# A change to a kernel

A Trainium2 kernel in Tile. Each change is traced through the code before it is run; then its result is given, and at the end why.

## The inputs

From the reference program:

~~~python
D_MODEL = 1024
BATCH = 1
SEQ = 1024
DEPTH = 1
N_GROUPS = 4
GROUP_WIDTH = D_MODEL // N_GROUPS
D_MIX = N_GROUPS * GROUP_WIDTH
CONV_KERNEL = 31
MLA_HEADS = 4
MLA_NOPE = 64
MLA_ROPE = 32
MLA_V = GROUP_WIDTH // MLA_HEADS
MLA_Q_RANK = 192
MLA_KV_RANK = 128
ROPE_BASE = 10000.0
ATTN_BLOCK = 128
POOL_WINDOWS = (2, 4, 8, 16)
POOL_CH = GROUP_WIDTH // len(POOL_WINDOWS)
GMLP_HEADS = 4
GMLP_HEAD_DIM = GROUP_WIDTH // GMLP_HEADS
GMLP_CHUNK = 128
D_FF = 4 * D_MODEL
NORM_EPS = 1e-6
D_CONV_IN = 2 * GROUP_WIDTH
D_MLA_IN = MLA_Q_RANK + MLA_KV_RANK + MLA_ROPE
D_POOL_IN = GROUP_WIDTH
D_GMLP_IN = 2 * GROUP_WIDTH
D_IN = D_CONV_IN + D_MLA_IN + D_POOL_IN + D_GMLP_IN
kernel_name = "hybrid_parallel_head_group_trunk"
_drawn_inputs = setup_inputs
def setup_inputs(seed: int = 0) -> dict:
    key = jax.random.key(seed)
    ks = jax.random.split(key, 24)
    def normal(k, shape, scale):
        return jax.random.normal(k, shape, jnp.float32) * scale
    def gain(k, shape):
        return 1.0 + normal(k, shape, 0.05)
    positions = (jnp.arange(SEQ, dtype=jnp.int32)[None, :]
                 + jax.random.randint(ks[1], (BATCH, 1), 0, 1024, dtype=jnp.int32))
    return {
        'x': normal(ks[0], (BATCH, SEQ, D_MODEL), 1.0),
        'positions': positions,
        'mix_norm_g': gain(ks[2], (DEPTH, D_MODEL)),
        'w_in': normal(ks[3], (DEPTH, D_MODEL, D_IN), D_MODEL ** -0.5),
        'conv_dw_w': normal(ks[4], (DEPTH, CONV_KERNEL, GROUP_WIDTH), CONV_KERNEL ** -0.5),
        'conv_dw_b': normal(ks[5], (DEPTH, GROUP_WIDTH), 0.02),
        'conv_ln_g': gain(ks[6], (DEPTH, GROUP_WIDTH)),
        'conv_ln_b': normal(ks[7], (DEPTH, GROUP_WIDTH), 0.02),
        'conv_pw_w': normal(ks[8], (DEPTH, GROUP_WIDTH, GROUP_WIDTH), GROUP_WIDTH ** -0.5),
        'mla_q_norm_g': gain(ks[9], (DEPTH, MLA_Q_RANK)),
        'mla_w_uq': normal(ks[10], (DEPTH, MLA_Q_RANK, MLA_HEADS * (MLA_NOPE + MLA_ROPE)), MLA_Q_RANK ** -0.5),
        'mla_kv_norm_g': gain(ks[11], (DEPTH, MLA_KV_RANK)),
        'mla_w_ukv': normal(ks[12], (DEPTH, MLA_KV_RANK, MLA_HEADS * (MLA_NOPE + MLA_V)), MLA_KV_RANK ** -0.5),
        'pool_w': normal(ks[13], (DEPTH, len(POOL_WINDOWS), POOL_CH, POOL_CH), POOL_CH ** -0.5),
        'pool_scale': gain(ks[14], (DEPTH, GROUP_WIDTH)),
        'gmlp_norm_g': gain(ks[15], (DEPTH, GROUP_WIDTH)),
        'gmlp_ws': normal(ks[16], (DEPTH, GMLP_HEADS, GMLP_CHUNK, GMLP_CHUNK), GMLP_CHUNK ** -0.5),
        'gmlp_bs': 1.0 + normal(ks[17], (DEPTH, GMLP_HEADS, GMLP_CHUNK), 0.1),
        'group_norm_g': gain(ks[18], (DEPTH, N_GROUPS, GROUP_WIDTH)),
        'w_out': normal(ks[19], (DEPTH, D_MIX, D_MODEL), D_MIX ** -0.5),
        'ffn_norm_g': gain(ks[20], (DEPTH, D_MODEL)),
        'w_ff1': normal(ks[21], (DEPTH, D_MODEL, D_FF), D_MODEL ** -0.5),
        'w_ff2': normal(ks[22], (DEPTH, D_FF, D_MODEL), D_FF ** -0.5),
        'final_norm_g': gain(ks[23], (D_MODEL,)),
    }
def setup_inputs(seed=0):
    import zlib
    import numpy as np
    out = dict(_drawn_inputs(seed))
    spreads = {}
    factors = {'conv_dw_b': 3.403,
     'conv_ln_b': 7.512,
     'mla_q_norm_g': 2.918,
     'pool_scale': 3.129,
     'gmlp_norm_g': 5.846}
    for name, (base, spread) in spreads.items():
        noise = np.random.default_rng([zlib.crc32(name.encode()), seed]).standard_normal(out[name].shape)
        drawn = base * np.exp(spread * noise) if base else spread * noise
        out[name] = __import__('jax').numpy.asarray(drawn.astype(out[name].dtype))
    for name, factor in factors.items():
        out[name] = (out[name] * factor).astype(out[name].dtype)
    return out
~~~

## The kernel

This version passes the check below. Parts that the changes do not touch are left out, as marked.

~~~python
import math
import numpy as np
import concourse.bass as bass
from concourse import mybir
F32 = mybir.dt.float32
F32R = mybir.dt.float32r
BF16 = mybir.dt.bfloat16
I32 = mybir.dt.int32
AF = mybir.ActivationFunctionType
ALU = mybir.AluOpType
AX = mybir.AxisListType
P = 128
NW = 5
NRAW = 2
NB = 8
NM = 2
NPT = (7, 13)
NWARM = 16
T = 1024
NT = T // P
D = 1024
KD = D // P
FF = 4096
NFT = FF // P
GW = 256
CK = 31
NH = 4
EPS = 1e-6
NEG = -(2.0 ** 100)
QK_SCALE = 96 ** -0.5
WINDOWS = (2, 4, 8, 16)
TWO_PI = 2.0 * math.pi
# ... lines 33 to 35 left out
MAGIC = 1.5 * 2.0 ** 23
C_PS = 0
C_LNG = 2
C_LNB = 4
C_DWB = 6
C_QG0 = 8
C_G1 = 9
C_KVG = 10
C_GG = 11
C_BS = 19
C_INVF = 23
C_PHASE = 24
C_PHN = 25
C_SIGN = 26
C_INVW = 27
C_RC = 29
C_DWW = 61
C_MIXG = C_DWW + 2 * CK
C_FFNG = C_MIXG + KD
NCOL = C_FFNG + KD
def trunk_kernel(tc, a):
# ... lines 57 to 61 left out
    with (
        tc.tile_pool(name="sb", bufs=1) as sb,
        tc.tile_pool(name="ps", bufs=1, space=bass.MemoryType.PSUM) as ps,
        tc.tile_pool(name="hbm", bufs=1, space=bass.MemoryType.DRAM) as hbm,
    ):
        _trunk(tc, nc, act, dve, pool, pe, sb, ps, hbm, a)
def _trunk(tc, nc, act, dve, pool, pe, sb, ps, hbm, a):
    LO, HI = slice(0, 64), slice(64, 128)
    PASSES = ((0, 0), (0, 1), (1, 0))
    def const(shape, name, dt=F32):
        return sb.tile(shape, dt, tag=name, name=name)
    BUFS = {"A": 4, "H": 4, "B": NB, "O": 4, "P": 4, "K": 4, "V": 4, "Z": 4}
    def U(tag, name, shape, dt=F32):
        return sb.tile([P] + shape, dt, tag=tag, name=name, bufs=BUFS[tag])
    def pair(tag, name, shape):
        return [U(tag, name + "_h", shape, F32R), U(tag, name + "_l", shape, F32R)]
    class HL:
        def __init__(self, name):
            self.part = [wslot(name + x) for x in "hl"]
        def __getitem__(self, key):
            p, x, c = key
            return self.part[x][p, c]
    def wslot(name):
        return sb.tile([P, 1024], F32R, tag="w", name=name, bufs=2 * NW)
    def M(name, shape):
        return sb.tile([P] + shape, F32, tag="M", name=name, bufs=NM)
    def N(name):
        return sb.tile([P, 512], F32, tag="N", name=name, bufs=1)
    def small(n, name, bufs=2):
        return sb.tile([P, n], F32, tag=name, name=name, bufs=bufs)
    def X(name):
        return ps.tile([P, 1024], F32, tag="X", name=name, bufs=2)
    def W(name):
        return ps.tile([P, 512], F32, tag="W", name=name, bufs=2)
    def K(name):
        return ps.tile([P, 512], F32, tag="K", name=name, bufs=1)
    def O(name):
        return ps.tile([P, 512], F32, tag="O", name=name, bufs=1)
    def split(h, l, src):
        act.activation(h, src, AF.Copy)
        dve.tensor_sub(l, src, h.bitcast(F32))
    def split_scaled(h, l, src, col):
        act.activation(h, src, AF.Copy, scale=col)
        dve.scalar_tensor_tensor(l, src, col, h.bitcast(F32), ALU.mult, ALU.subtract)
    def load_raw(src, n, name):
        raw = sb.tile([P, 1024], F32, tag="raw", name=name, bufs=NRAW)
        nc.sync.dma_start(raw[:, :n], src)
        return raw
    def split_w(raw, n, name, col=None, sub=None):
        w = HL(name)
        if sub is not None and sub is not dve:
# ... lines 113 to 120 left out
        return w
    def load_w(src, n, name, col=None, sub=None):
        return split_w(load_raw(src, n, name + "_raw"), n, name, col, sub)
    def mm3(out, lhs, rhs, start, stop, more=False):
        for i, (x, y) in enumerate(PASSES):
            pe.matmul(out, lhs(x), rhs(y), start=start and i == 0, stop=stop and i == 2, skip_group_check=more)
    def power(out, ssq, n, name, scale, expo):
        ms = small(n, name + "_ms")
        pool.tensor_scalar(ms, ssq, scale, EPS, ALU.mult, ALU.add)
        pool.tensor_tensor(out, ms, expo[:, :n], ALU.pow)
    def rstd(ssq, n, name, scale=1.0):
        rs = small(n, name + "_rs")
        power(rs, ssq, n, name, scale, nhalf)
        return rs
# ... lines 135 to 161 left out
    def load_xT(hf, kk):
        xraw[hf, kk] = U("O", "xraw", [1024])
        nc.sync.dma_start(xraw[hf, kk], a["xT"][hf, kk])
    def split_xT(hf, kk):
        raw = xraw[hf, kk]
        xT[hf][kk] = pair("B", "xT%d%d" % (hf, kk), [2, 512])
        for j in range(2):
            split_scaled(xT[hf][kk][0][:, j, :], xT[hf][kk][1][:, j, :], raw[:, j * 512:(j + 1) * 512],
                         cols[:, C_MIXG + 2 * kk + j:C_MIXG + 2 * kk + j + 1])
    def xk(hf, k, y, lo=0, hi=512):
        return xT[hf][k // 2][y][:, k % 2, lo:hi]
    xin = []
    def load_x(t):
        xin.append(U("V", "xin", [D]))
        nc.sync.dma_start(xin[t], a["x"][t])
# ... lines 177 to 186 left out
    def zmm(b, w, hf, ks=range(KD)):
        for k in ks:
            mm3(b, lambda x: w[:, x, k * P:(k + 1) * P], lambda y: xk(hf, k, y), k == 0, k == KD - 1)
    ycv = [None, None]
    acc = [None, None]
    def conv_gate(i, hf, ba, bg):
        sl = slice(hf * 512, (hf + 1) * 512)
        th = M("th", [512])
        dve.tensor_mul(th, bg, rb[:, sl])
        dve.scalar_tensor_tensor(ycv[i][:, sl], ba, 0.5, rb[:, sl], ALU.mult, ALU.mult)
        act.activation(th, th, AF.Tanh, scale=0.5)
        dve.scalar_tensor_tensor(ycv[i][:, sl], th, 1.0, ycv[i][:, sl], ALU.add, ALU.mult)
    wraw, wcm = [], []
    for i in range(2):
        wraw.append(sb.tile([P, 1024], F32, tag="raw", name="wcm%d_raw" % i, bufs=NRAW))
# ... lines 202 to 255 left out
    def tap0(i, hf):
        if hf == 0:
            acc[i] = U("K", "acc%d" % i, [T])
        sl = slice(hf * 512, (hf + 1) * 512)
        act.activation(acc[i][:, sl], ycv[i][:, sl], AF.Identity,
                       scale=cols[:, C_DWW + i * CK + CK - 1:C_DWW + i * CK + CK], bias=cols[:, C_DWB + i:C_DWB + i + 1])
    def lag(i, k, hf):
        lo, hi = max(k, hf * 512), (hf + 1) * 512
        return cols[:, C_DWW + i * CK + CK - 1 - k:C_DWW + i * CK + CK - k], ycv[i][:, lo - k:hi - k], acc[i][:, lo:hi]
    def pool_taps(hf, n):
        for k in range(1, n + 1):
            c, ya, aa = lag(1, k, hf)
            tap = U("Z", "tap", [512])[:, :ya.shape[1]]
            act.activation(tap, ya, AF.Copy, scale=c)
            pool.tensor_tensor(aa, aa, tap, ALU.add)
    def conv_taps(hf, n):
        todo = [(0, k) for k in range(1, CK)]
        for j, k in enumerate(range(n + 1, CK)):
            todo.insert(2 * j + n + 1, (1, k))
        for i, k in todo:
            c, ya, aa = lag(i, k, hf)
            dve.scalar_tensor_tensor(aa, ya, c, aa, ALU.mult, ALU.add)
# ... lines 278 to 282 left out
    for i in range(2):
# ... lines 284 to 288 left out
        dve.tensor_mul(zp[i], b, rb)
    def addsh(dst, src, sh, rows):
        pool.tensor_tensor(dst[rows, sh:], src[rows, sh:], src[rows, :T - sh], ALU.add)
        pool.tensor_scalar(dst[rows, :sh], src[rows, :sh], 1.0, 0.0, ALU.mult, ALU.add)
    def window_out(win, i):
        rc = small(16, "rc16", 2)
        dve.tensor_mul(rc, win[:, 0:16], cols[:, C_RC + 16 * i:C_RC + 16 * (i + 1)])
        dve.tensor_sub(rc, rc, zp[i][:, 0:16])
        dve.scalar_tensor_tensor(zp[i], win, cols[:, C_INVW + i:C_INVW + i + 1], zp[i], ALU.mult, ALU.subtract)
        dve.tensor_copy(zp[i][:, 0:16], rc)
    ALL = slice(0, P)
# ... lines 300 to 311 left out
    CS = const([P, T], "CS")
# ... lines 313 to 323 left out
    act.activation(CS, ang, AF.Sin, scale=cols[:, C_SIGN:C_SIGN + 1])
    wz = {}
    def z_load(name, s):
        src, width = {"zgm": (a["w_gm"], 512), "zml": (a["w_ml"], 352)}[name]
        wz[name, s] = load_w(src[s], 2 * width, name + str(s))
# ... lines 329 to 349 left out
        rs = rstd(ssq, 1, "gr", 1.0 / GW)
# ... lines 351 to 365 left out
        rs = rstd(ssq, 2, "mr")
# ... lines 367 to 370 left out
    h = [None] * NT
    def load_wo(grp, ct, sub):
        wo[grp, ct] = load_w(a["w_out"][grp * 2 + ct], 1024, "wo%d_%d" % (grp, ct),
                             cols[:, C_GG + grp * 2 + ct:C_GG + grp * 2 + ct + 1], sub)
    def load_h(t):
        h[t] = U("AH"[t // 4], "h%d" % t, [D])
        nc.sync.dma_start(h[t], a["x"][t])
    def col_rstd(b, ss, n, name):
# ... lines 379 to 383 left out
        rs = small(4, name + "_cr")
        pool.tensor_tensor(rs[:, :n], ms[:, :n], nhalf[:, :n], ALU.pow)
        return rs
    def wo_acc(oT, rs, grp, t, name):
        b = X(name)
        for n in range(2):
# ... lines 390 to 393 left out
    def wo_tile(grp, hf, j):
        oT, rs = outs[grp, hf]
        wo_acc(lambda ct, x, lo: oT[x][:, ct, lo:lo + P], rs[:, j:j + 1], grp, 4 * hf + j, "wo")
    def gmlp_chain(hf, wst):
# ... lines 398 to 422 left out
        return oT, rstd(ssq, 4, "ogr", 1.0 / GW)
    def cm_tail(banks, scale_col, oT, name):
        ss = U("VP"[scale_col is None], "ss", [2, 512])
        for ct in range(2):
# ... lines 427 to 437 left out
        banks = []
# ... lines 439 to 459 left out
        rs = rstd(mv.rearrange("p (j c) -> p j c", c=2)[:, :, 1], 2, "lnr")
# ... lines 461 to 481 left out
        banks = []
# ... lines 483 to 507 left out
    def load_ws():
        wsr = load_raw(a["ws"], 640, "wsr")
        ws3 = wsr[:, 0:512].rearrange("p (h i) -> p h i", h=4)
        dve.tensor_mul(ws3, ws3, wsr[:, 512:640].unsqueeze(1).broadcast_to([P, 4, P]))
        return small_w(wsr, 512, "P", "wst")
    def small_w(raw, n, tag, name):
        w = U(tag, name, [2, n], F32R)
        split(w[:, 0], w[:, 1], raw[:, :n])
        return w
# ... lines 517 to 530 left out
    def rope_rows(hd):
        return (HI, LO)[hd % 2]
# ... lines 533 to 539 left out
    def kb_new(hf, hd):
        kb[hf][hd] = U("BK"[hf == 0], "kb%d%d" % (hf, hd), [2, 512], F32R)
        if hd > 1:
            r = rope_rows(hd)
            pool.tensor_scalar(kb[hf][hd][r], kb[hf][hd - 2][r].bitcast(F32), 1.0, 0.0, ALU.mult, ALU.add)
        return kb[hf][hd]
# ... lines 546 to 568 left out
        for c0 in range(0, n, 512):
# ... lines 570 to 600 left out
    def attend(hd, qp, pts):
# ... lines 602 to 604 left out
        for kp in range(nk // 2):
            b = W("ptb")
            diag = kp == nk // 2 - 1
            PT = U("Z", "PT", [2, 512], F32R)
# ... lines 609 to 636 left out
    def att_rstd(qp):
        rsA[qp] = col_rstd(K("ssA"), ssA[0][:, qp * 256:(qp + 1) * 256], 2, "cr")
    def att_tile(t):
        qp, o = t // 2, oA[t // 4]
        wo_acc(lambda ct, x, lo: o[ct][:, x, lo:lo + P], rsA[qp][:, t % 2:t % 2 + 1], 1, t, "woa")
    def h_norm(t):
        jk = M("hjunk", [512]).bitcast(BF16)
        act.activation(jk, h[t], AF.Square, accum_out=ssh[:, t:t + 1])
        power(rs2[:, t:t + 1], ssh[:, t:t + 1], 1, "gr", 1.0 / D, nhalf)
        act.activation(h[t], h[t], AF.Copy, scale=rs2[:, t:t + 1])
    def att_h(t):
        att_tile(t)
        h_norm(t)
    KH = KD // 2
    NPAIR = NFT // 2
    NEARLY = 10
    NCH = 4
    def unit(tag, name):
        return U(tag, name, [2, 512], F32R)
    def low(t):
        return t[:, 1].bitcast(F32)
    def high(t):
        return t[:, 0].bitcast(F32)
    def split_to(t, src):
        split(t[:, 0], t[:, 1], src)
        return t
    hb = {}
    raw_b = {}
    def transposed(hf, ks):
# ... lines 666 to 671 left out
    def hn_T0(kk):
        ks = (2 * kk, 2 * kk + 1)
        for k, (src, col) in zip(ks, transposed(0, ks)):
            t = hb["B11" if k < KH else "B21", k % KH] = unit("BBBK"[kk], "hnT")
            split_scaled(t[:, 0], t[:, 1], src, col)
    def hn_T1(j):
        (b12, g12), (b22, g22) = transposed(1, (j, j + KH))
        r = U("Z", "hb_raw", [1024])
        t1, r22 = r[:, 0:512], r[:, 512:]
        raw_b[j] = U("P", "hb_raw2", [2, 512])
        t2, t3 = raw_b[j][:, 0], raw_b[j][:, 1]
        act.activation(r22, b22, AF.Copy, scale=g22)
        b11 = hb["B11", j]
        dve.scalar_tensor_tensor(t1, b12, g12, high(b11), ALU.mult, ALU.subtract)
        dve.scalar_tensor_tensor(t3, b12, g12, r22, ALU.mult, ALU.subtract)
        dve.tensor_sub(t1, t1, low(b11))
        dve.tensor_sub(t2, r22, t1)
        hb["T1", j] = split_to(unit("BO"[j // 2], "hnT1"), t1)
        hb["B22", j] = split_to(unit("VVKO"[j], "hnB22") if j < 2 else unit("KO"[j // 3], "hnB22"), r22)
    def combine_2(j):
        t2, t3, b21 = raw_b[j][:, 0], raw_b[j][:, 1], hb["B21", j]
        r = sb.tile([P, 512], F32, tag="raw", name="hb_raw4", bufs=NRAW)
        dve.tensor_sub(r, high(b21), t2)
        dve.tensor_add(r, r, low(b21))
        hb["T2", j] = split_to(unit("Z", "hnT2"), t2)
        hb["T3", j] = split_to(unit("VVKO"[j], "hnT3"), t3)
        raw_b[j] = r
    def combine_3(j):
        hb["T4", j] = split_to(unit("P", "hnT4"), raw_b[j])
    def mm_half(b, w, name, start):
        for j in range(KH):
            mm3(b, lambda x: w[:, x, j * P:(j + 1) * P], lambda y: hb[name, j][:, y, :],
                start and j == 0, j == KH - 1, not start)
    def slot(name):
        return wslot(name).rearrange("p (x c) -> p x c", x=2)
    def E(name):
        return sb.tile([P, 512], F32, tag="e", name=name, bufs=1)
    def dram(name, n, dt=F32):
        return hbm.tile([P, n], dt, tag=name, name=name, bufs=1)
    fr = [[dram("fr%d_%d" % (p, i), 1024) for i in range(2)] for p in range(NPAIR)]
    fs = [{q: dram("fs%d_%d" % (p, q), 1024) for q in (0, 1, 3)} for p in range(NPAIR)]
    m1 = [dram("m1_%d" % p, 512) for p in range(NEARLY)]
    def f_out(p, q, b, s, f, stage):
        dve.tensor_add(f, b, s)
        dve.scalar_tensor_tensor(f, f, 0.0, f, ALU.max, ALU.mult)
        pool.dma_start(fr[p][q // 2][:, (q % 2) * 512:(q % 2 + 1) * 512], f)
        if q != 2:
            t = split_to(stage("fst"), f)
            pool.dma_start(fs[p][q], t.rearrange("p x c -> p (x c)").bitcast(F32))
    def load_w1(p, i, tag=None):
        raw = U(tag, "w1_raw", [1024]) if tag else sb.tile([P, 1024], F32, tag="raw", name="w1_raw", bufs=NRAW)
        nc.sync.dma_start(raw, a["w_ff1"][2 * p + i])
        return raw
    hs = [dram("hs%d" % t, D) for t in range(NT // 2)]
    def h_away():
        for t in range(4):
            nc.sync.dma_start(hs[t], h[4 + t])
    def h_back():
        for t in range(4):
            h[4 + t] = U("H", "h_back", [D])
            nc.sync.dma_start(h[4 + t], hs[t])
    def early(p):
        ra = load_w1(p, 0)
        w11 = split_to(slot("w1e"), ra[:, 0:512])
        w12 = split_to(slot("w1e"), ra[:, 512:])
        b = W("ffe")
        mm_half(b, w11, "B11", True)
        s1 = M("s1e", [512])
        act.activation(s1, b, AF.Copy)
        pool.dma_start(m1[p], s1)
        b = W("ffe")
        mm_half(b, w12, "B21", True)
        f_out(p, 0, b, s1, (E, N)[p % 2]("fe"), lambda n: sb.tile([P, 2, 512], F32R, tag="CS", name=n, bufs=1))
    def ff1_pair(p):
        ra, rb_ = load_w1(p, 0, "H"), load_w1(p, 1)
        a11, a12, a21, a22 = ra[:, 0:512], ra[:, 512:], rb_[:, 0:512], rb_[:, 512:]
        b = X("ffxy")
        bx, by = b[:, 0:512], b[:, 512:]
        s1 = E("s1")
        if p < NEARLY:
            nc.sync.dma_start(s1, m1[p])
            if p < 2:
                pe.matmul(bx, hb["B11", 0][:, 0, 0:P], hb["B11", 0][:, 0, :], start=True, stop=True)
            act.activation(bx, s1, AF.Copy)
        else:
            w11 = split_to(slot("w1s"), a11)
        dve.tensor_add(a21, a21, a22)
        dve.tensor_sub(a11, a21, a11)
        ws1 = split_to(slot("w1s"), a21)
        if p >= NEARLY:
            mm_half(bx, w11, "B11", True)
            act.activation(s1, bx, AF.Copy)
        mm_half(by, ws1, "T1", True)
        s5 = N("s5")
        act.activation(s5, by, AF.Copy)
        ws2 = split_to(slot("w1s"), a11)
        if p >= NEARLY:
            w12 = split_to(slot("w1s"), a12)
        dve.tensor_sub(a12, a12, a11)
        mm_half(bx, ws2, "T2", False)
        s2 = M("s2", [512])
        act.activation(s2, bx, AF.Copy)
        if p >= NEARLY:
            bz = W("ffz")
            mm_half(bz, w12, "B21", True)
            f_out(p, 0, bz, s1, s1, slot)
        w22 = split_to(slot("w1s"), a22)
        dve.tensor_sub(a22, a11, a22)
        bv = (K, O)[p % 2]("ffv")
        mm_half(bv, w22, "T4", True)
        s4 = M("s4", [512])
        act.activation(s4, bv, AF.Copy)
        ws3 = split_to(slot("w1s"), a22)
        mm_half(bx, ws3, "T3", False)
        f_out(p, 1, bx, s4, s4, slot)
        f_out(p, 3, bx, s5, s5, slot)
        ws4 = split_to(slot("w1s"), a12)
        mm_half(by, ws4, "B22", False)
        f_out(p, 2, by, s2, s2, slot)
    def f_split(src):
        return [split_to(unit("B", "fop"), x) for x in src]
    def w_split(src):
        return [split_to(slot("w2op"), x) for x in src]
    def f_load(pp, q):
        t = [unit("B", "fop") for p in pp]
        for x, p in zip(t, pp):
            nc.sync.dma_start(x.rearrange("p x c -> p (x c)").bitcast(F32), fs[p][q])
        return t
    def add_h(t, n, b, lo=0, hi=512):
        hs = h[t][:, n * 512 + lo:n * 512 + hi]
        dve.scalar_tensor_tensor(hs, b, rs2[:, t:t + 1], hs, ALU.mult, ALU.add)
    def product(b, fop, wop, start, then, js=range(4)):
        for j in js:
            for i in range(NCH):
                mm3(b[j], lambda x: fop[i][:, x, j * P:(j + 1) * P], lambda y: wop[i][:, y, :],
                    start and i == 0, i == NCH - 1, not start)
            then(j)
    def ff2_chunk(c, last):
        pp = range(NCH * c, NCH * (c + 1))
        fu, wu = [], []
        for p in pp:
            wu.append([U("ZP"[i], "w2_raw", [2, 512]) for i in range(2)])
            nc.sync.dma_start(wu[-1][0].rearrange("p x c -> p (x c)"), a["w_ff2"][2 * p])
        a11 = f_load(pp, 0)
        for i, p in enumerate(pp):
            nc.sync.dma_start(wu[i][1].rearrange("p x c -> p (x c)"), a["w_ff2"][2 * p + 1])
        a12 = f_load(pp, 1)
        for p in pp:
            fu.append([U("KO"[i], "f_raw", [2, 512]) for i in range(2)])
            for i in (1, 0):
                nc.sync.dma_start(fu[-1][i].rearrange("p x c -> p (x c)"), fr[p][i])
        b11, b12 = [w[0][:, 0] for w in wu], [w[0][:, 1] for w in wu]
        b21, b22 = [w[1][:, 0] for w in wu], [w[1][:, 1] for w in wu]
        f11, f12 = [f[0][:, 0] for f in fu], [f[0][:, 1] for f in fu]
        f21, f22 = [f[1][:, 0] for f in fu], [f[1][:, 1] for f in fu]
        xa = [X("ffa") for i in range(2)]
        A = [xa[j // 2][:, (j % 2) * 512:(j % 2 + 1) * 512] for j in range(4)]
        B = [W("ffb0"), W("ffb1"), K("ffb2"), O("ffb3")]
        wop = w_split(b11)
        product(A, a11, wop, True, lambda j: add_h(j, 0, A[j]))
        wop = w_split(b21)
        product(B, a12, wop, True, lambda j: add_h(j, 0, B[j]))
        t2 = []
        for i in range(NCH):
            dve.tensor_sub(f11[i], f11[i], f21[i])
            dve.tensor_add(f21[i], f21[i], f22[i])
            dve.tensor_sub(f22[i], f22[i], f11[i])
            dve.tensor_sub(b11[i], b12[i], b11[i])
            t2.append(U("V", "t2", [512]))
            dve.tensor_sub(t2[i], b22[i], b11[i])
        fop, wop = f_split(f22), w_split(t2)
        product(A, fop, wop, False, lambda j: add_h(j, 1, A[j]))
        for i in range(NCH):
            dve.tensor_sub(f12[i], f12[i], f22[i])
            dve.tensor_sub(b12[i], b22[i], b12[i])
            dve.tensor_sub(b21[i], b21[i], t2[i])
        fop, wop = f_split(f21), w_split(b11)
        product(B, fop, wop, True, lambda j: add_h(4 + j, 1, B[j]))
        fop, wop = f_split(f12), w_split(b22)
        def first(j):
            add_h(j, 1, B[j])
            if last:
                final(j)
        product(B, fop, wop, False, first)
        fop, wop = f_split(f11), w_split(b12)
        product(A, fop, wop, False, lambda j: add_h(4 + j, 1, A[j]))
        fop, wop = f_load(pp, 3), w_split(b21)
        def second(j):
            add_h(4 + j, 0, A[j])
            if last:
                final(4 + j)
        product(A, fop, wop, False, second, range(4 - last))
        if last:
            final_tile(fop, wop, A[3])
    def final_tile(fop, wop, b):
        t = NT - 1
        jk, ssq, ms = M("fjunk2", [512]).bitcast(BF16), small(4, "lnr_ms"), small(4, "ogs")
        pieces = [(512, 1024), (0, 256), (256, 512)]
        for n, (lo, hi) in enumerate(pieces):
            if n:
                for i in range(NCH):
                    mm3(b[:, lo:hi], lambda x: fop[i][:, x, 3 * P:], lambda y: wop[i][:, y, lo:hi],
                        False, i == NCH - 1, True)
                add_h(t, 0, b[:, lo:hi], lo, hi)
            act.activation(jk[:, lo:hi], h[t][:, lo:hi], AF.Square, accum_out=ssq[:, n:n + 1])
            pool.tensor_scalar(ms[:, n:n + 1], ssq[:, n:n + 1], 1.0 / D, epsr[:, t:t + 1] if n == 0 else ms[:, n - 1:n],
                               ALU.mult, ALU.add)
        rs = small(1, "mr_rs")
        pool.tensor_tensor(rs, ms[:, 2:3], nhalf[:, 0:1], ALU.pow)
        for lo, hi in pieces:
            dve.scalar_tensor_tensor(h[t][:, lo:hi], h[t][:, lo:hi], rs, fgain[:, lo:hi], ALU.mult, ALU.mult)
            nc.sync.dma_start(a["out"][t][:, lo:hi], h[t][:, lo:hi])
    def final(t):
        jk = M("fjunk", [512]).bitcast(BF16)
        ssq = small(1, "mssq")
        act.activation(jk, h[t], AF.Square, accum_out=ssq)
        ms, rs = small(1, "mr_ms"), small(1, "mr_rs")
        pool.tensor_scalar(ms, ssq, 1.0 / D, epsr[:, t:t + 1], ALU.mult, ALU.add)
        pool.tensor_tensor(rs, ms, nhalf[:, 0:1], ALU.pow)
        dve.scalar_tensor_tensor(h[t], h[t], rs, fgain, ALU.mult, ALU.mult)
        nc.sync.dma_start(a["out"][t], h[t])
    wst = load_ws()
    pw = small_w(load_raw(a["pool_w"], 256, "pw_raw"), 256, "P", "pw")
    def gmlp(hf):
        outs[3, hf] = gmlp_chain(hf, wst)
# ... lines 897 to 1104 left out
    todo = [lambda j=j: hn_T1(j) for j in range(KH)]
    for j in range(KH):
        todo.append(lambda j=j: combine_2(j))
        todo.append(lambda j=j: combine_3(j))
    for p in range(NEARLY):
        early(p)
        if p >= 1:
            for g in todo[:2 if p > 4 else 1]:
                todo.pop(0)()
    for g in todo:
        g()
    h_away()
    for p in range(NPAIR):
        ff1_pair(p)
    for c in range(NPAIR // NCH):
        if c == NPAIR // NCH - 1:
            fgain = sb.tile([P, D], F32, tag="raw", name="gain_fin", bufs=NRAW)
            nc.sync.dma_start(fgain, a["fin_g"].partition_broadcast(P))
        if c == 0:
            h_back()
        ff2_chunk(c, c == NPAIR // NCH - 1)
def _layout(i):
    f = {k: np.asarray(v) for k, v in i.items()}
    c = np.ascontiguousarray
    w_in = f["w_in"][0]
    def slab(w):
        k, n = w.shape
        return w.reshape(k // P, P, n).transpose(1, 0, 2)
    def cmt(lo):
        return slab(w_in[:, lo:lo + P]).reshape(P, KD * P)
    o = {}
    o["x"] = f["x"][0].reshape(NT, P, D)
# ... lines 1137 to 1165 left out
        lo = (g % 2) * 64
# ... lines 1167 to 1172 left out
    cols = np.zeros((P, NCOL), np.float32)
    def put(c0, v):
        v = np.asarray(v, np.float32).reshape(-1, P).T
        cols[:, c0:c0 + v.shape[1]] = v
# ... lines 1177 to 1189 left out
    cols[:, C_INVF] = np.tile(inv, 8)
    cols[:, C_SIGN] = 1.0
    for lo in (0, 64):
# ... lines 1193 to 1205 left out
def kernel(**inputs):
# ... lines 1207 to 1213 left out
    for name, v in arrays.items():
        feeds["in_" + name] = v
        aps[name] = nc.dram_tensor("in_" + name, v.shape, mybir.dt.from_np(v.dtype), kind="ExternalInput").ap()
    aps["out"] = nc.dram_tensor("out_0", (NT, P, D), F32, kind="ExternalOutput").ap()
# ... lines 1218 to 1222 left out
~~~

## The check

Each version is built for the chip and then run in the instruction-level simulator with its race detector on. The run must end, and the outputs must be finite and agree with the reference within bounds. A version can fail by a data race, a semaphore race, a deadlock, NaN or inf, wrong values, a read of memory that it has not written, or a refusal by the build. The simulator fills memory that was never written with NaN and refuses most reads of bytes that still belong to an earlier tile. Tile gives a tile its slot at its first write; tiles of one tag take their slots in the order in which the code first writes them, while other ready work may be reordered; a deadlock over slots is found when the kernel is built.

## Change 1, to the kernel above

~~~diff
--- before.py
+++ after.py
@@ -649,7 +649,8 @@
         h_norm(t)
     KH = KD // 2
     NPAIR = NFT // 2
-    NEARLY = 10
+    NEARLY = 12
+    AHEAD = 4
     NCH = 4
     def unit(tag, name):
         return U(tag, name, [2, 512], F32R)
@@ -686,15 +687,15 @@
         dve.scalar_tensor_tensor(t3, b12, g12, r22, ALU.mult, ALU.subtract)
         dve.tensor_sub(t1, t1, low(b11))
         dve.tensor_sub(t2, r22, t1)
-        hb["T1", j] = split_to(unit("BO"[j // 2], "hnT1"), t1)
-        hb["B22", j] = split_to(unit("VVKO"[j], "hnB22") if j < 2 else unit("KO"[j // 3], "hnB22"), r22)
+        hb["T1", j] = split_to(unit("V", "hnT1"), t1)
+        hb["B22", j] = split_to(unit("O", "hnB22"), r22)
     def combine_2(j):
         t2, t3, b21 = raw_b[j][:, 0], raw_b[j][:, 1], hb["B21", j]
-        r = sb.tile([P, 512], F32, tag="raw", name="hb_raw4", bufs=NRAW)
+        r = M("hb_raw4", [512])
         dve.tensor_sub(r, high(b21), t2)
         dve.tensor_add(r, r, low(b21))
         hb["T2", j] = split_to(unit("Z", "hnT2"), t2)
-        hb["T3", j] = split_to(unit("VVKO"[j], "hnT3"), t3)
+        hb["T3", j] = split_to(unit("BK"[j // 2], "hnT3"), t3)
         raw_b[j] = r
     def combine_3(j):
         hb["T4", j] = split_to(unit("P", "hnT4"), raw_b[j])
@@ -711,166 +712,272 @@
     fr = [[dram("fr%d_%d" % (p, i), 1024) for i in range(2)] for p in range(NPAIR)]
     fs = [{q: dram("fs%d_%d" % (p, q), 1024) for q in (0, 1, 3)} for p in range(NPAIR)]
     m1 = [dram("m1_%d" % p, 512) for p in range(NEARLY)]
-    def f_out(p, q, b, s, f, stage):
-        dve.tensor_add(f, b, s)
-        dve.scalar_tensor_tensor(f, f, 0.0, f, ALU.max, ALU.mult)
-        pool.dma_start(fr[p][q // 2][:, (q % 2) * 512:(q % 2 + 1) * 512], f)
-        if q != 2:
-            t = split_to(stage("fst"), f)
-            pool.dma_start(fs[p][q], t.rearrange("p x c -> p (x c)").bitcast(F32))
-    def load_w1(p, i, tag=None):
-        raw = U(tag, "w1_raw", [1024]) if tag else sb.tile([P, 1024], F32, tag="raw", name="w1_raw", bufs=NRAW)
-        nc.sync.dma_start(raw, a["w_ff1"][2 * p + i])
-        return raw
+    class Step:
+        def __init__(self, mm, ops=(), sums=(), loads=(), pre=None, post=None, split=None):
+            self.mm, self.ops, self.sums, self.loads = mm, ops, sums, loads
+            self.pre, self.post, self.split = pre, post, split
+            self.now = []
+    class Op:
+        def __init__(self, alloc, src):
+            self.alloc, self.src = alloc, src
+        def hi(self):
+            self.t = self.alloc()
+            act.activation(self.t[:, 0], self.src(), AF.Copy)
+        def lo(self):
+            dve.tensor_sub(self.t[:, 1], self.src(), high(self.t))
+    def run(steps):
+        def prep(k):
+            if k < len(steps):
+                for o in steps[k].ops:
+                    o.hi()
+                for o in steps[k].ops:
+                    o.lo()
+                for f in steps[k].sums:
+                    f()
+        def loads(k):
+            if k < len(steps):
+                for f in steps[k].loads:
+                    f()
+        with tc.manual_schedule():
+            for k in range(2 * AHEAD):
+                loads(k)
+            for k in range(AHEAD):
+                prep(k)
+            for k in range(len(steps) + 1):
+                loads(k + 2 * AHEAD)
+                if k and steps[k - 1].post:
+                    steps[k - 1].post()
+                prep(k + AHEAD)
+                for f in steps[k].now if k < len(steps) else ():
+                    f()
+                if k and steps[k - 1].split:
+                    steps[k - 1].split()
+                if k < len(steps):
+                    if steps[k].pre:
+                        steps[k].pre()
+                    steps[k].mm()
+    def w_slot():
+        return slot("wop")
     hs = [dram("hs%d" % t, D) for t in range(NT // 2)]
     def h_away():
         for t in range(4):
             nc.sync.dma_start(hs[t], h[4 + t])
     def h_back():
         for t in range(4):
-            h[4 + t] = U("H", "h_back", [D])
+            h[4 + t] = U("Z", "h_back", [D])
             nc.sync.dma_start(h[4 + t], hs[t])
-    def early(p):
-        ra = load_w1(p, 0)
-        w11 = split_to(slot("w1e"), ra[:, 0:512])
-        w12 = split_to(slot("w1e"), ra[:, 512:])
-        b = W("ffe")
-        mm_half(b, w11, "B11", True)
-        s1 = M("s1e", [512])
-        act.activation(s1, b, AF.Copy)
-        pool.dma_start(m1[p], s1)
-        b = W("ffe")
-        mm_half(b, w12, "B21", True)
-        f_out(p, 0, b, s1, (E, N)[p % 2]("fe"), lambda n: sb.tile([P, 2, 512], F32R, tag="CS", name=n, bufs=1))
-    def ff1_pair(p):
-        ra, rb_ = load_w1(p, 0, "H"), load_w1(p, 1)
-        a11, a12, a21, a22 = ra[:, 0:512], ra[:, 512:], rb_[:, 0:512], rb_[:, 512:]
-        b = X("ffxy")
-        bx, by = b[:, 0:512], b[:, 512:]
-        s1 = E("s1")
-        if p < NEARLY:
-            nc.sync.dma_start(s1, m1[p])
-            if p < 2:
-                pe.matmul(bx, hb["B11", 0][:, 0, 0:P], hb["B11", 0][:, 0, :], start=True, stop=True)
-            act.activation(bx, s1, AF.Copy)
-        else:
-            w11 = split_to(slot("w1s"), a11)
-        dve.tensor_add(a21, a21, a22)
-        dve.tensor_sub(a11, a21, a11)
-        ws1 = split_to(slot("w1s"), a21)
-        if p >= NEARLY:
-            mm_half(bx, w11, "B11", True)
-            act.activation(s1, bx, AF.Copy)
-        mm_half(by, ws1, "T1", True)
-        s5 = N("s5")
-        act.activation(s5, by, AF.Copy)
-        ws2 = split_to(slot("w1s"), a11)
-        if p >= NEARLY:
-            w12 = split_to(slot("w1s"), a12)
-        dve.tensor_sub(a12, a12, a11)
-        mm_half(bx, ws2, "T2", False)
-        s2 = M("s2", [512])
-        act.activation(s2, bx, AF.Copy)
-        if p >= NEARLY:
-            bz = W("ffz")
-            mm_half(bz, w12, "B21", True)
-            f_out(p, 0, bz, s1, s1, slot)
-        w22 = split_to(slot("w1s"), a22)
-        dve.tensor_sub(a22, a11, a22)
-        bv = (K, O)[p % 2]("ffv")
-        mm_half(bv, w22, "T4", True)
-        s4 = M("s4", [512])
-        act.activation(s4, bv, AF.Copy)
-        ws3 = split_to(slot("w1s"), a22)
-        mm_half(bx, ws3, "T3", False)
-        f_out(p, 1, bx, s4, s4, slot)
-        f_out(p, 3, bx, s5, s5, slot)
-        ws4 = split_to(slot("w1s"), a12)
-        mm_half(by, ws4, "B22", False)
-        f_out(p, 2, by, s2, s2, slot)
-    def f_split(src):
-        return [split_to(unit("B", "fop"), x) for x in src]
-    def w_split(src):
-        return [split_to(slot("w2op"), x) for x in src]
-    def f_load(pp, q):
-        t = [unit("B", "fop") for p in pp]
-        for x, p in zip(t, pp):
-            nc.sync.dma_start(x.rearrange("p x c -> p (x c)").bitcast(F32), fs[p][q])
-        return t
+    def f_whole(p, q, b, s, f):
+        dve.tensor_add(f, b, s)
+        dve.scalar_tensor_tensor(f, f, 0.0, f, ALU.max, ALU.mult)
+        pool.dma_start(fr[p][q // 2][:, (q % 2) * 512:(q % 2 + 1) * 512], f)
+    def f_parts(p, q, f, t):
+        split_to(t, f)
+        pool.dma_start(fs[p][q], t.rearrange("p x c -> p (x c)").bitcast(F32))
+    class Pair:
+        def __init__(self, p):
+            self.p = p
+        def load(self, i, tag=None):
+            t = U(tag, "w1_raw", [1024]) if tag else sb.tile([P, 1024], F32, tag="raw", name="w1_raw", bufs=NRAW)
+            nc.sync.dma_start(t, a["w_ff1"][2 * self.p + i])
+            for j in range(2):
+                setattr(self, "a%d%d" % (i + 1, j + 1), t[:, j * 512:(j + 1) * 512])
+        def op(self, name):
+            return Op(w_slot, lambda: getattr(self, name))
+        def keep(self, name, tile, b):
+            setattr(self, name, tile(name))
+            act.activation(getattr(self, name), b, AF.Copy)
+        def early(self):
+            o1, o2 = self.op("a11"), self.op("a12")
+            def one():
+                self.bx = W("ffe")
+                mm_half(self.bx, o1.t, "B11", True)
+            def one_post():
+                self.keep("m1", lambda n: M(n, [512]), self.bx)
+                pool.dma_start(m1[self.p], self.m1)
+            def two():
+                self.bz = W("ffe")
+                mm_half(self.bz, o2.t, "B21", True)
+            def two_post():
+                self.f = (E if self.p % 2 == 0 and self.p < NEARLY - 4 else N)("fe")
+                f_whole(self.p, 0, self.bz, self.m1, self.f)
+            def two_split():
+                f_parts(self.p, 0, self.f, sb.tile([P, 2, 512], F32R, tag="CS", name="fst", bufs=1))
+            return [Step(one, [o1], loads=[lambda: self.load(0)], post=one_post),
+                    Step(two, [o2], post=two_post, split=two_split)]
+        def bank(self):
+            t = X("ffxy")
+            self.bx, self.by = t[:, 0:512], t[:, 512:]
+        def seed(self):
+            self.bank()
+            if self.p < 2:
+                pe.matmul(self.bx, hb["B11", 0][:, 0, 0:P], hb["B11", 0][:, 0, :], start=True, stop=True)
+            act.activation(self.bx, self.s1, AF.Copy)
+        def load_m1(self):
+            self.s1 = E("s1")
+            nc.sync.dma_start(self.s1, m1[self.p])
+        def sum1(self):
+            dve.tensor_add(self.a21, self.a21, self.a22)
+        def sum2(self):
+            dve.tensor_sub(self.a11, self.a21, self.a11)
+        def sum3(self):
+            dve.tensor_sub(self.a22, self.a11, self.a22)
+        def sum4(self):
+            dve.tensor_sub(self.a12, self.a12, self.a11)
+        def steps(self, nxt):
+            p, whole = self.p, self.p >= NEARLY
+            S = {}
+            def product(name, wop, bank, tok, start, **kw):
+                o = self.op(wop)
+                S[name] = Step(lambda: mm_half(bank(), o.t, tok, start), [o], **kw)
+            def z():
+                self.bz = W("ffz")
+                return self.bz
+            def v():
+                self.bv = (K, O)[p % 2]("ffv")
+                return self.bv
+            def x():
+                return self.bx
+            def y():
+                return self.by
+            def out(q, b, s):
+                return dict(post=lambda: f_whole(p, q, b(), getattr(self, s), getattr(self, s)),
+                            split=lambda: f_parts(p, q, getattr(self, s), slot("fst")))
+            def both():
+                f_whole(p, 1, self.bx, self.s4, self.s4)
+                f_whole(p, 3, self.bx, self.s5, self.s5)
+            def both_split():
+                f_parts(p, 1, self.s4, slot("fst"))
+                f_parts(p, 3, self.s5, slot("fst"))
+            mt = lambda n: M(n, [512])
+            load = [lambda: self.load(0, "H"), lambda: self.load(1)]
+            last = [nxt.sum1] if nxt else []
+            if whole:
+                product("P1", "a11", x, "B11", True, loads=load, pre=self.bank, post=lambda: self.keep("s1", E, self.bx))
+                product("P5", "a21", y, "T1", True, sums=[self.sum2], post=lambda: self.keep("s5", N, self.by))
+                product("P4", "a22", v, "T4", True, post=lambda: self.keep("s4", mt, self.bv))
+                product("P6", "a11", x, "T2", False, sums=[self.sum3], post=lambda: self.keep("s2", mt, self.bx))
+                product("P2", "a12", z, "B21", True, sums=[self.sum4], **out(0, lambda: self.bz, "s1"))
+                order = ("P1", "P5", "P4", "P6", "P2", "P7", "P3")
+            else:
+                product("P5", "a21", y, "T1", True, sums=[self.sum2], loads=load, pre=self.seed,
+                        post=lambda: self.keep("s5", N, self.by))
+                product("P6", "a11", x, "T2", False, post=lambda: self.keep("s2", mt, self.bx))
+                product("P4", "a22", v, "T4", True, sums=[self.sum3, self.sum4], post=lambda: self.keep("s4", mt, self.bv))
+                order = ("P5", "P6", "P4", "P7", "P3")
+            product("P7", "a22", x, "T3", False, post=both, split=both_split)
+            product("P3", "a12", y, "B22", False, sums=last,
+                    post=lambda: f_whole(p, 2, self.by, self.s2, self.s2))
+            return [S[n] for n in order]
     def add_h(t, n, b, lo=0, hi=512):
         hs = h[t][:, n * 512 + lo:n * 512 + hi]
         dve.scalar_tensor_tensor(hs, b, rs2[:, t:t + 1], hs, ALU.mult, ALU.add)
-    def product(b, fop, wop, start, then, js=range(4)):
-        for j in js:
+    class Chunk:
+        SPEC = {
+            "M1": ("A", True, 0, "b11", 0, 0), "M2": ("B", True, 1, "b21", 0, 0),
+            "M6": ("A", False, "f22", "t2", 0, 1), "M5": ("B", True, "f21", "b11", 4, 1),
+            "M7": ("A", False, "f11", "b12", 4, 1), "M3": ("B", False, "f12", "b22", 0, 1),
+            "M4": ("A", False, 3, "b21", 4, 0),
+        }
+        def __init__(self, c):
+            pp = [NCH * c + i for i in range(NCH)]
+            self.last = c == NPAIR // NCH - 1
+            self.r = {}
+            def parts(q, tag):
+                def one(i):
+                    t = self.r[q, i] = unit(tag, "fop")
+                    nc.sync.dma_start(t.rearrange("p x c -> p (x c)").bitcast(F32), fs[pp[i]][q])
+                return one
+            def whole(names, tag, src):
+                def one(i):
+                    t = U(tag, "raw_" + names[0], [2, 512])
+                    nc.sync.dma_start(t.rearrange("p x c -> p (x c)"), src(pp[i]))
+                    self.r[names[0], i], self.r[names[1], i] = t[:, 0], t[:, 1]
+                return one
+            self.load = {
+                0: parts(0, "V"), 1: parts(1, "B"), 3: parts(3, "B"),
+                "w1": whole(("b11", "b12"), "H", lambda p: a["w_ff2"][2 * p]),
+                "w2": whole(("b21", "b22"), "P", lambda p: a["w_ff2"][2 * p + 1]),
+                "f1": whole(("f11", "f12"), "K", lambda p: fr[p][0]),
+                "f2": whole(("f21", "f22"), "O", lambda p: fr[p][1]),
+            }
+        def sub(self, d, x, y, i):
+            dve.tensor_sub(self.r[d, i], self.r[x, i], self.r[y, i])
+        def sums(self, name, i):
+            r = self.r
+            if name == "S1":
+                dve.tensor_add(r["f21", i], r["f21", i], r["f22", i])
+            elif name == "T2":
+                if i % 2 == 0:
+                    t = sb.tile([P, 2, 512], F32, tag="raw", name="t2", bufs=NRAW)
+                    r["t2", i], r["t2", i + 1] = t[:, 0], t[:, 1]
+                self.sub("t2", "b22", "b11", i)
+            else:
+                self.sub(*{"S3": ("f11", "f11", "f21"), "S2": ("f22", "f22", "f11"), "S4": ("f12", "f12", "f22"),
+                           "T1": ("b11", "b12", "b11"), "T3": ("b12", "b22", "b12"),
+                           "T4": ("b21", "b21", "t2")}[name], i)
+        def banks(self, which):
+            if which == "A":
+                xa = [X("ffa") for i in range(2)]
+                self.A = [xa[j // 2][:, (j % 2) * 512:(j % 2 + 1) * 512] for j in range(4)]
+            else:
+                self.B = [W("ffb0"), W("ffb1"), K("ffb2"), O("ffb3")]
+        def steps(self, nxt, first):
+            S = {}
+            for m, (bank, start, f, w, t0, half) in self.SPEC.items():
+                wops = [Op(w_slot, lambda w=w, i=i: self.r[w, i]) for i in range(NCH)]
+                fops = [Op(lambda: unit("B", "fop"), lambda f=f, i=i: self.r[f, i]) for i in range(NCH)]
+                def fop(i, f=f, fops=fops):
+                    return self.r[f, i] if isinstance(f, int) else fops[i].t
+                for j in range(4):
+                    def pre(m=m, bank=bank, j=j):
+                        if j == 0 and m in ("M1", "M2"):
+                            self.banks(bank)
+                    def mm(bank=bank, start=start, j=j, fop=fop, wops=wops):
+                        for i in range(NCH):
+                            mm3(getattr(self, bank)[j], lambda x: fop(i)[:, x, j * P:(j + 1) * P],
+                                lambda y: wops[i].t[:, y, :], start and i == 0, i == NCH - 1, not start)
+                    def post(m=m, bank=bank, j=j, t0=t0, half=half):
+                        add_h(t0 + j, half, getattr(self, bank)[j])
+                        if self.last and m in ("M3", "M4"):
+                            final(t0 + j)
+                    if self.last and m == "M4" and j == 3:
+                        mm = lambda fop=fop, wops=wops: final_tile(fop, wops, self.A[3])
+                        post = None
+                    S[m, j] = Step(mm, [wops[j]] + ([] if isinstance(f, int) else [fops[j]]), pre=pre, post=post)
+            def now(m, j, *fs_):
+                S[m, j].now += fs_
+            def mk(name, i, c=self):
+                return lambda: c.sums(name, i)
+            def ld(name, i, c=self):
+                return lambda: c.load[name](i)
+            for j in range(4):
+                if first:
+                    now("M1", j, mk("S3", j), mk("S1", j), mk("T1", j))
+                else:
+                    now("M1", j, mk("S2", j), mk("T1", j))
+                now("M6", j, mk("T3", j))
+                now("M5", j, mk("S4", j))
+                now("M7", j, mk("T4", j))
+                now("M3", j, ld(3, j))
+                if nxt:
+                    now("M6", j, ld(0, j, nxt))
+                    now("M7", j, ld("w1", j, nxt), ld("f2", j, nxt))
+                    now("M3", j, ld("f1", j, nxt))
+                    now("M4", j, ld("w2", j, nxt), ld(1, j, nxt), mk("S3", j, nxt), mk("S1", j, nxt))
             for i in range(NCH):
-                mm3(b[j], lambda x: fop[i][:, x, j * P:(j + 1) * P], lambda y: wop[i][:, y, :],
-                    start and i == 0, i == NCH - 1, not start)
-            then(j)
-    def ff2_chunk(c, last):
-        pp = range(NCH * c, NCH * (c + 1))
-        fu, wu = [], []
-        for p in pp:
-            wu.append([U("ZP"[i], "w2_raw", [2, 512]) for i in range(2)])
-            nc.sync.dma_start(wu[-1][0].rearrange("p x c -> p (x c)"), a["w_ff2"][2 * p])
-        a11 = f_load(pp, 0)
-        for i, p in enumerate(pp):
-            nc.sync.dma_start(wu[i][1].rearrange("p x c -> p (x c)"), a["w_ff2"][2 * p + 1])
-        a12 = f_load(pp, 1)
-        for p in pp:
-            fu.append([U("KO"[i], "f_raw", [2, 512]) for i in range(2)])
-            for i in (1, 0):
-                nc.sync.dma_start(fu[-1][i].rearrange("p x c -> p (x c)"), fr[p][i])
-        b11, b12 = [w[0][:, 0] for w in wu], [w[0][:, 1] for w in wu]
-        b21, b22 = [w[1][:, 0] for w in wu], [w[1][:, 1] for w in wu]
-        f11, f12 = [f[0][:, 0] for f in fu], [f[0][:, 1] for f in fu]
-        f21, f22 = [f[1][:, 0] for f in fu], [f[1][:, 1] for f in fu]
-        xa = [X("ffa") for i in range(2)]
-        A = [xa[j // 2][:, (j % 2) * 512:(j % 2 + 1) * 512] for j in range(4)]
-        B = [W("ffb0"), W("ffb1"), K("ffb2"), O("ffb3")]
-        wop = w_split(b11)
-        product(A, a11, wop, True, lambda j: add_h(j, 0, A[j]))
-        wop = w_split(b21)
-        product(B, a12, wop, True, lambda j: add_h(j, 0, B[j]))
-        t2 = []
-        for i in range(NCH):
-            dve.tensor_sub(f11[i], f11[i], f21[i])
-            dve.tensor_add(f21[i], f21[i], f22[i])
-            dve.tensor_sub(f22[i], f22[i], f11[i])
-            dve.tensor_sub(b11[i], b12[i], b11[i])
-            t2.append(U("V", "t2", [512]))
-            dve.tensor_sub(t2[i], b22[i], b11[i])
-        fop, wop = f_split(f22), w_split(t2)
-        product(A, fop, wop, False, lambda j: add_h(j, 1, A[j]))
-        for i in range(NCH):
-            dve.tensor_sub(f12[i], f12[i], f22[i])
-            dve.tensor_sub(b12[i], b22[i], b12[i])
-            dve.tensor_sub(b21[i], b21[i], t2[i])
-        fop, wop = f_split(f21), w_split(b11)
-        product(B, fop, wop, True, lambda j: add_h(4 + j, 1, B[j]))
-        fop, wop = f_split(f12), w_split(b22)
-        def first(j):
-            add_h(j, 1, B[j])
-            if last:
-                final(j)
-        product(B, fop, wop, False, first)
-        fop, wop = f_split(f11), w_split(b12)
-        product(A, fop, wop, False, lambda j: add_h(4 + j, 1, A[j]))
-        fop, wop = f_load(pp, 3), w_split(b21)
-        def second(j):
-            add_h(4 + j, 0, A[j])
-            if last:
-                final(4 + j)
-        product(A, fop, wop, False, second, range(4 - last))
-        if last:
-            final_tile(fop, wop, A[3])
-    def final_tile(fop, wop, b):
+                if first:
+                    now(*(("M1", 3), ("M2", 0), ("M2", 1), ("M2", 2))[i], mk("T2", i), mk("S2", i))
+                else:
+                    now(*(("M1", 2), ("M1", 3), ("M2", 0), ("M2", 1))[i], mk("T2", i))
+            return list(S.values())
+    def final_tile(fop, wops, b):
         t = NT - 1
         jk, ssq, ms = M("fjunk2", [512]).bitcast(BF16), small(4, "lnr_ms"), small(4, "ogs")
         pieces = [(512, 1024), (0, 256), (256, 512)]
         for n, (lo, hi) in enumerate(pieces):
             if n:
                 for i in range(NCH):
-                    mm3(b[:, lo:hi], lambda x: fop[i][:, x, 3 * P:], lambda y: wop[i][:, y, lo:hi],
+                    mm3(b[:, lo:hi], lambda x: fop(i)[:, x, 3 * P:], lambda y: wops[i].t[:, y, lo:hi],
                         False, i == NCH - 1, True)
                 add_h(t, 0, b[:, lo:hi], lo, hi)
             act.activation(jk[:, lo:hi], h[t][:, lo:hi], AF.Square, accum_out=ssq[:, n:n + 1])
@@ -879,8 +986,12 @@
         rs = small(1, "mr_rs")
         pool.tensor_tensor(rs, ms[:, 2:3], nhalf[:, 0:1], ALU.pow)
         for lo, hi in pieces:
-            dve.scalar_tensor_tensor(h[t][:, lo:hi], h[t][:, lo:hi], rs, fgain[:, lo:hi], ALU.mult, ALU.mult)
+            dve.scalar_tensor_tensor(h[t][:, lo:hi], h[t][:, lo:hi], rs, fin["g"][:, lo:hi], ALU.mult, ALU.mult)
             nc.sync.dma_start(a["out"][t][:, lo:hi], h[t][:, lo:hi])
+    fin = {}
+    def load_gain():
+        fin["g"] = sb.tile([P, D], F32, tag="CS", name="gain_fin", bufs=1)
+        nc.sync.dma_start(fin["g"], a["fin_g"].partition_broadcast(P))
     def final(t):
         jk = M("fjunk", [512]).bitcast(BF16)
         ssq = small(1, "mssq")
@@ -888,7 +999,7 @@
         ms, rs = small(1, "mr_ms"), small(1, "mr_rs")
         pool.tensor_scalar(ms, ssq, 1.0 / D, epsr[:, t:t + 1], ALU.mult, ALU.add)
         pool.tensor_tensor(rs, ms, nhalf[:, 0:1], ALU.pow)
-        dve.scalar_tensor_tensor(h[t], h[t], rs, fgain, ALU.mult, ALU.mult)
+        dve.scalar_tensor_tensor(h[t], h[t], rs, fin["g"], ALU.mult, ALU.mult)
         nc.sync.dma_start(a["out"][t], h[t])
     wst = load_ws()
     pw = small_w(load_raw(a["pool_w"], 256, "pw_raw"), 256, "P", "pw")
@@ -1102,27 +1213,27 @@
         att_h(4)
     dve.tensor_mul(epsr, rs2, rs2)
     dve.tensor_scalar(epsr, epsr, EPS, None, ALU.mult)
-    todo = [lambda j=j: hn_T1(j) for j in range(KH)]
+    pairs = [Pair(p) for p in range(NPAIR)]
+    chunks = [Chunk(c) for c in range(NPAIR // NCH)]
+    steps = [x for p in pairs[:NEARLY] for x in p.early()]
     for j in range(KH):
-        todo.append(lambda j=j: combine_2(j))
-        todo.append(lambda j=j: combine_3(j))
+        steps[7 + 2 * j].now.append(lambda j=j: hn_T1(j))
+        steps[15 + 2 * j].now += [lambda j=j: combine_2(j), lambda j=j: combine_3(j)]
+    steps[2 * NEARLY - AHEAD - 1].now.append(pairs[0].sum1)
+    steps[14].now.append(h_away)
+    for p in pairs:
+        steps += p.steps(pairs[p.p + 1] if p.p + 1 < NPAIR else None)
     for p in range(NEARLY):
-        early(p)
-        if p >= 1:
-            for g in todo[:2 if p > 4 else 1]:
-                todo.pop(0)()
-    for g in todo:
-        g()
-    h_away()
-    for p in range(NPAIR):
-        ff1_pair(p)
-    for c in range(NPAIR // NCH):
-        if c == NPAIR // NCH - 1:
-            fgain = sb.tile([P, D], F32, tag="raw", name="gain_fin", bufs=NRAW)
-            nc.sync.dma_start(fgain, a["fin_g"].partition_broadcast(P))
-        if c == 0:
-            h_back()
-        ff2_chunk(c, c == NPAIR // NCH - 1)
+        steps[2 * NEARLY + 5 * p - (4 if p else 6)].now.append(pairs[p].load_m1)
+    tail = steps[-7:]
+    c0 = chunks[0]
+    for n, name in ((1, "w1"), (2, 0), (3, "w2"), (4, 1), (5, "f1"), (6, "f2")):
+        tail[n].now += [lambda i=i, name=name: c0.load[name](i) for i in range(NCH)]
+    tail[6].now.append(h_back)
+    for c, ch in enumerate(chunks):
+        steps += ch.steps(chunks[c + 1] if c + 1 < len(chunks) else None, c == 0)
+    steps[-20].now.append(load_gain)
+    run(steps)
 def _layout(i):
     f = {k: np.asarray(v) for k, v in i.items()}
     c = np.ascontiguousarray
~~~

### Trace

1. The diff, in order.
- `NEARLY` 10 to 12, `AHEAD = 4`: `m1` gets two more DRAM tiles.
- `hn_T1`/`combine_2`: T1 moves to V, B22 to O, T3 to B/K, `hb_raw4` from "raw" to M.
- `f_out`, `early`, `ff1_pair`, `ff2_chunk` go. `Step`, `Op`, `run`, `Pair`, `Chunk` come, under `tc.manual_schedule()`.
- `h_back` moves from H to Z; `fgain` from "raw" to CS as `fin["g"]`.
- The driver becomes one step list: 24 early steps, 12×5 + 4×7 ff1 steps, 4×28 ff2 steps.

2. Resident operands at the start of ff1. `hn_T0` puts B11 0..3 and B21 0,1 in B (6) and B21 2,3 in K (2). T3 `"BK"[j // 2]` adds 2 to B and 2 to K: B 8 of 8, K 4 of 4. T1 fills V 4, B22 fills O 4, T2 Z 4, T4 P 4. Every sum equals its `BUFS` entry. `hb_raw2` holds four P slots by step 13; `combine_2(j)` reads it last before `combine_3(j)` asks for P. `hb_raw` in Z is dead after its two splits. No slot is missing.

3. Order inside step k: loads(k+8), post(k-1), prep(k+4), now(k), split(k-1), pre, mm(k). `hn_T1` is at 7, 9, 11, 13 and `h_away` at 14, so the transposes of h[4..7] precede the move. The first `load(0, "H")` belongs to step 24, so it is issued at k=16, after `h_away`. Which PSUM tag `transposed` uses is left out; on either X or W the earlier tiles have had their posts issued.

4. The raw tag has two slots, yet `for k in range(2 * AHEAD): loads(k)` issues pairs 0..3 before any prep. Is this a cycle? Pair 2's DMA waits on the sync queue for the ScalarE and VectorE reads of pair 0 in prep(0) and prep(1). Those need only pair 0's DMA, ahead on that queue. At k=0, loads(8) is pair 4, waiting on prep(4), prep(5), which need pair 2. Each wait points backwards on sync; neither compute queue waits on a later DMA. How `manual_schedule` orders across engines is not printed; each engine keeping its own order suffices here, and slots are granted in writing order.

5. ff1 loads. A pair starting at s has `a21,a22` in raw, last read by P7's prep at s-1 and the sums before it. Pair p+2's load is issued at s+2, later. H has four slots, with room. At the joint, pair 0's raw load at k=16 waits for pair 10's prep at steps 16 and 17. That points forward in step, but only from sync to compute, and it resolves.

6. Early sums and the single-slot tags. E holds `fe` for p=0,2,4,6; the last is split at step 14. `load_m1` of pair 0 is at 24-6=18. For p=1 it is at 25, while `seed` of pair 0 read `s1` at 24. For p=11 it is at 75, and pair 10's seed is at 74. Pair 12 `keep`s `s1` in E after seed(11). N: `fe` of pair 11 is split at 24, `s5` of pair 0 is written at 25. M at step 15: `m1` of pair 7 plus `hb_raw4`, two of two, the second dead after `combine_3` in that same step. Enough.

7. Algebra of `Pair`. Required: ws1=a21+a22, ws2=ws1-a11, a12-ws2, original a22, ws2-a22. `sum1` for pair 0 is at steps[19], before prep(24) at k=20; for others it comes in the previous P3's prep, after their load (s-3 against s for five-step pairs, s-1 against s+2 for seven). In `prep`, operands split before `sums`: whole pairs split a11, then a21, then `sum2`; a22 split in P4 before `sum3` in P6's prep; a12 split before `sum4`. Short pairs do `sum3, sum4` after P4's split. Outputs: q0=P2+s1, q1=bx+s4, q3=bx+s5, q2=by+s2, as before.

8. PSUM in ff1. Could `act.activation(bx, self.s1, AF.Copy)` be overwritten instead of added to? The Trainium skill's PSUM page says a matmul without first_mm adds where the bit is set, and ScalarE writes leave bits alone. For p=0,1 a start=True matmul over 512 columns sets both X slots' bx bits; P5's start clears only `by`, another bank. Later pairs inherit set bits. P6 therefore adds to the seed.

9. Tail, P1 P5 P4 P6 P2 P7 P3. w1 in H at tail[1]: three slots free, the fourth after P3's prep at tail[2]; M1's prep starts at tail[3]. V at tail[2] after P5's product. P at tail[3] after P4. B at tail[4]: B11's four were released by P1. K at tail[5]: two free, two wait on P7. O at tail[6] waits on P3; Z for `h_back` was released by P6. The PE products waited on have their operands prepared already, so sync's waits end.

10. Tag "w", ten slots. At (M,3) the live ones are four of this product and four of the next, 8. At tail[6]: P3, four M1 operands and up to three `fst`, again 8. Since mm(M,0) reads all four `wops`, are they ready? prep reaches (M,0)+4, so (M,3) is prepared.

11. B in ff2, eight slots. M2 holds part 1 while M6 is split; M6/M5, M5/M7, M7/M3, then part 3 is loaded at M3 against M3's four; part 1 of the next chunk at M4 replaces M3's. Each pair totals 8, and the replaced four had their products issued a group earlier.

12. In-place sums, chunk 0, i=0: S3, S1, T1 at (M1,0), T2 and S2 at (M1,3), M6's prep at (M2,0). i=3: T1 at (M1,3), T2/S2 at (M2,2), M6's prep at (M2,3). T3 at M6 before M7's prep at M5; S4 at M5 before M3's prep at M7; T4 at M7 before M4's prep at M3. b11 was split for M1 four steps before T1. Later chunks: S3, S1 at the prior M4, S2 at (M1,j), T2 from (M1,2) on after T1. `t2` takes both raw slots, dead by M7.

13. Next-chunk loads: V at M6 after M1; H and O at M7 after b12's split at M5, f21's at M6 and S4 at M5; K at M3 after f12's split at M7; P at M4 after b21's split at M3. Every overwritten raw has been read.

14. Banks. A is reallocated at (M1,0) `pre`, after the post of (M4,3) in that step. M5 starts B anew after M2's posts; M3 adds to it. M7 before M3 swaps independent banks. h(j,0), h(j,1), h(4+j,0), h(4+j,1) receive the same seven products.

15. Last chunk: `steps[-20]` is (M6,0), so the gain is issued before `final` at M3's posts; the CS tile of `fst` was read by then. `final_tile` replaces (M4,3)'s product and its post is None; h[7]'s upper half is complete after M7. Loop variables are bound by defaults in `Chunk.steps`, so no late binding.

16. Weighing: no slot cycle, stale operand or unset name was found. The riskiest new access is the eight-step-ahead load into two raw slots, closed by prep(0), prep(1) depending only on earlier sync entries; what remains is the unprinted behaviour of `manual_schedule`. The forecast is a pass, with a build-time slot deadlock as the likeliest alternative.

Verdict before the run: it passes the check (chance of passing: 77 in 100).

### Result

The version passed the check. It also gave the right result on a Trainium2 chip.

## Why change 1 passed

A near version deadlocked:

~~~text
DeadlockException: Deadlock detected!
Tile w1_raw_4538 (needed by I-4539, InstDMACopy from kernel.py::781) is waiting for a slot of tag 'raw' of pool 'sb' (bufs=2); all of that tag's slots are held by w1_raw_4333, w1_raw_4396.
Tile ffe_4498 (needed by I-4499, InstMatmult from kernel.py::126) is waiting for a slot of tag 'W' of pool 'ps' (bufs=2); all of that tag's slots are held by ffe_4442, ffe_4466.
Tile fe_4455 (needed by I-4456, InstTensorTensor from kernel.py::770) is waiting for a slot of tag 'e' of pool 'sb' (bufs=1); all of that tag's slots are held by s1_4398.
If the tiles on a line above must be live at the same time, raise bufs= for their tag or give some of them another tag.
[cut]
~~~

From that version to this one:

~~~diff
--- before.py
+++ after.py
@@ -799,5 +799,5 @@
                 mm_half(self.bz, o2.t, "B21", True)
             def two_post():
-                self.f = (E, N)[self.p % 2]("fe")
+                self.f = (E if self.p % 2 == 0 and self.p < NEARLY - 4 else N)("fe")
                 f_whole(self.p, 0, self.bz, self.m1, self.f)
             def two_split():
@@ -860,5 +860,5 @@
                 order = ("P1", "P5", "P4", "P6", "P2", "P7", "P3")
             else:
-                product("P5", "a21", y, "T1", True, sums=[self.sum2], loads=load + [self.load_m1], pre=self.seed,
+                product("P5", "a21", y, "T1", True, sums=[self.sum2], loads=load, pre=self.seed,
                         post=lambda: self.keep("s5", N, self.by))
                 product("P6", "a11", x, "T2", False, post=lambda: self.keep("s2", mt, self.bx))
@@ -1224,4 +1224,6 @@
     for p in pairs:
         steps += p.steps(pairs[p.p + 1] if p.p + 1 < NPAIR else None)
+    for p in range(NEARLY):
+        steps[2 * NEARLY + 5 * p - (4 if p else 6)].now.append(pairs[p].load_m1)
     tail = steps[-7:]
     c0 = chunks[0]
~~~

The weak place is tag "e", which has `bufs=1` and serves both `fe` of the early pairs and `s1` of the ff1 pairs. Tiles of one tag are first written in the order in which the code writes them, so a load written ahead holds the slot until its own reader, and a tile written between the two must wait. If that reader in turn lies behind the waiting write, nothing moves.

In the near version `load_m1` sat in `loads` and ran eight steps ahead. Pair 0's `s1` was therefore written at step 16, while its reader `seed` comes at step 24. `(E, N)[self.p % 2]("fe")` still wanted E for pairs 8 and 10, at steps 18 and 22. The message shows this: `fe_4455` waits for tag 'e', held by `s1_4398`. `fe` is likely pair 8's. The 'raw' and 'W' lines are likely consequences, since VectorE stops at `fe` and later operands are never split.

Two lines prevent it. `self.p < NEARLY - 4` leaves E to pairs 0, 2, 4 and 6, the last split at step 14. `steps[2 * NEARLY + 5 * p - (4 if p else 6)]` writes pair 0's `s1` at 18, pair 1's at 25 and pair 11's at 75, each after the slot's previous tile was last read (14 for `fe` of pair 6, 24 for pair 0's `s1`, 74 for pair 10's). N takes pairs 8 to 11, whose last `fe` is split at 24, before `s5` at 25.

The rule, one slot and a first-write order that must not put a waiter ahead of the holder's reader where that reader in turn lies behind the waiting write, comes from the code and the message.

The trace in hindsight. The forecast was right. Step 6 decided it: its recounted 14, 18, 24, 25, 74 and 75 are the ones that keep tag "e" free. Step 16 named the two raw slots as the riskiest access instead; the near version shows tag "e" was tighter.

Two slips, both harmless. Step 12 says `t2` is "dead by M7", but `T4` reads `t2` at M7, last at (M7,3). The next `t2` is written in the following chunk, so the conclusion stands. Step 5 gives P7's prep at s-1 and pair p+2's load at s+2 for any pair, but they hold only for five-step pairs that five-step pairs follow; in a seven-step pair P7's prep is at s+1 and the load of pair p+2 at s+6, still later.

Step 3 rested on the left-out `transposed`; steps 4 and 16 left open how `manual_schedule` orders work. The result settles that this order builds, ends and gives right values in the simulator; the chip run was right too.

To carry over. When a hand-ordered schedule issues loads ahead into a single-slot tag, list every first write to that tag in written order and check that each holder's last reader comes before the next writer.
